# A change to a kernel

A Trainium2 kernel in Tile for eight cores. Each change is traced through the code before it is run; then its result is given, and at the end why.

## The inputs

From the reference program:

~~~python
D_MODEL = 1024
BATCH = 1
SEQ = 1024
DEPTH = 2
GRID_W = 64
CTX_LEN = 256
N_FOURIER_GROUPS = 4
FOURIER_GROUP_DIM = D_MODEL // 8
FOURIER_WIDTH = N_FOURIER_GROUPS * FOURIER_GROUP_DIM
N_SGU_HEADS = 4
SGU_HEAD_DIM = D_MODEL // 8
SGU_WIDTH = N_SGU_HEADS * SGU_HEAD_DIM
CHUNK = 128
EVEN_IN_WIDTH = FOURIER_WIDTH + 2 * SGU_WIDTH
EVEN_OUT_WIDTH = FOURIER_WIDTH + SGU_WIDTH
NA_HEADS = 16
NA_HEAD_DIM = D_MODEL // NA_HEADS
WIN_H = 8
WIN_W = 16
D_FF = 2816
CONV_W = 3
N_MOD = 6
EPS = 1e-6
NEG_INF = -1e30
N_EVEN = (DEPTH + 1) // 2
N_ODD = DEPTH // 2
kernel_name = "hybrid_fourier_sgu_natten_dit"
_drawn_inputs = setup_float32
def setup_float32(seed: int = 0) -> dict:
    key = jax.random.key(0)
    ks = jax.random.split(key, 24)
    nrm = jax.random.normal
    D = D_MODEL
    return {
        "x": nrm(ks[0], (BATCH, SEQ, D), jnp.float32),
        "c": nrm(ks[1], (BATCH, D), jnp.float32),
        "ctx": nrm(ks[2], (BATCH, CTX_LEN, D), jnp.float32),
        "c_ctx": nrm(ks[3], (D,), jnp.float32),
        "norm1_g": 1.0 + 0.1 * nrm(ks[4], (DEPTH, D), jnp.float32),
        "norm2_g": 1.0 + 0.1 * nrm(ks[5], (DEPTH, D), jnp.float32),
        "ada_w": 0.5 * D ** -0.5 * nrm(ks[6], (DEPTH, D, N_MOD * D), jnp.float32),
        "ada_b": 0.02 * nrm(ks[7], (DEPTH, N_MOD * D), jnp.float32),
        "even_w_in": D ** -0.5 * nrm(ks[8], (N_EVEN, D, EVEN_IN_WIDTH), jnp.float32),
        "even_w_s": CHUNK ** -0.5 * nrm(ks[9], (N_EVEN, N_SGU_HEADS, CHUNK, CHUNK), jnp.float32),
        "even_b_s": 1.0 + 0.1 * nrm(ks[10], (N_EVEN, N_SGU_HEADS, CHUNK), jnp.float32),
        "even_w_out": EVEN_OUT_WIDTH ** -0.5 * nrm(ks[11], (N_EVEN, EVEN_OUT_WIDTH, D), jnp.float32),
        "odd_w_qkv": D ** -0.5 * nrm(ks[12], (N_ODD, D, 3 * D), jnp.float32),
        "odd_q_g": 1.0 + 0.1 * nrm(ks[13], (N_ODD, NA_HEAD_DIM), jnp.float32),
        "odd_k_g": 1.0 + 0.1 * nrm(ks[14], (N_ODD, NA_HEAD_DIM), jnp.float32),
        "odd_rpb": 0.1 * nrm(ks[15], (N_ODD, NA_HEADS, 2 * WIN_H - 1, 2 * WIN_W - 1), jnp.float32),
        "odd_w_o": D ** -0.5 * nrm(ks[16], (N_ODD, D, D), jnp.float32),
        "ffn_w_up": D ** -0.5 * nrm(ks[17], (DEPTH, D, 2 * D_FF), jnp.float32),
        "ffn_conv_w": CONV_W ** -0.5 * nrm(ks[18], (DEPTH, CONV_W, D_FF), jnp.float32),
        "ffn_conv_b": 0.02 * nrm(ks[19], (DEPTH, D_FF), jnp.float32),
        "ffn_w_down": D_FF ** -0.5 * nrm(ks[20], (DEPTH, D_FF, D), jnp.float32),
    }
def setup_float32(seed=0):
    import zlib
    import numpy as np
    out = dict(_drawn_inputs(seed))
    spreads = {}
    factors = {'ctx': 2.769,
     'even_b_s': 3.456,
     'odd_q_g': 8.0,
     'odd_k_g': 8.0,
     'odd_rpb': 29.066,
     'ffn_conv_b': 8.0}
    for name, (base, spread) in spreads.items():
        noise = np.random.default_rng([zlib.crc32(name.encode()), seed]).standard_normal(out[name].shape)
        drawn = base * np.exp(spread * noise) if base else spread * noise
        out[name] = __import__('jax').numpy.asarray(drawn.astype(out[name].dtype))
    for name, factor in factors.items():
        out[name] = (out[name] * factor).astype(out[name].dtype)
    return out
def setup_inputs():
    return {k: jnp.asarray(v).astype(jnp.bfloat16) for k, v in setup_float32(0).items()}
~~~

## The kernel

This version passes the check below. Parts that the changes do not touch are left out, as marked.

~~~python
import math
from contextlib import ExitStack
import ml_dtypes
import numpy as np
import concourse.bass as bass
from concourse import mybir
from concourse.kernels.custom_comms.operand import DstId, remote_transfer
from concourse.libnrt import (
    PhysicalAddress,
    get_dma_mask_from_physical,
    logical_to_physical_core_id,
)
BF = mybir.dt.bfloat16
# ... lines 14 to 31 left out
OFFB = [0, 8, 24, 32]
ROW0 = [0, 4]
def host_tables():
    bf = ml_dtypes.bfloat16
    t = {}
    t["ident"] = np.eye(128, dtype=np.float32).astype(bf)
    a = np.arange(128)
    ang = 2 * np.pi * np.outer(a, a) / 128
    t["cs128"] = (np.concatenate([np.cos(ang), np.sin(ang)], 1) / math.sqrt(128)).astype(bf)
# ... lines 41 to 43 left out
    t["dftl"] = full.transpose(0, 2, 1, 3, 4).reshape(2, 128, 4 * 2 * 512).astype(bf).copy()
# ... lines 45 to 47 left out
    t["dftc"] = np.stack([np.cos(ang) / 16.0, -np.sin(ang) / 16.0], 1).reshape(2, 128, 512).astype(bf).copy()
# ... lines 49 to 83 left out
    t["nmask"] = nm.reshape(8, 128, 384).transpose(1, 0, 2).astype(bf).copy()
# ... lines 85 to 87 left out
def kernel(tc, ins, outs):
    nc = tc.nc
    T = {k: nc.inline_tensor(v, name="tbl_" + k) for k, v in host_tables().items()}
    with (
# ... lines 92 to 94 left out
        tc.tile_pool(name="dr", bufs=1, space=bass.MemoryType.DRAM) as dr,
    ):
        with tc.manual_schedule(engines={mybir.EngineType.Activation}):
            body(tc, nc, ins, outs, T, sb, wk, pp, dr)
def body(tc, nc, ins, outs, T, sb, wk, pp, dr):
    def big(name):
        return pp.tile([128, 1024], F32, name=name, tag="big", bufs=3)
    def sm(name, dt=F32):
        return pp.tile([128, 512 if dt == F32 else 1024], dt, name=name, tag="sm", bufs=2)
    cur = [None]
    def tl(shape, dt, name, **kw):
        return cur[0].tile(shape, dt, name=name, **kw)
    def tp(shape, dt, name, **kw):
        return sb.tile(shape, dt, name=name, **kw)
    def after(inst, gate, sync=True):
        if gate is not None:
            c = mybir.DependencyClass.Sync if sync else mybir.DependencyClass.NoSync
            tc.add_manual_dep(inst.ins, gate.ins.name, mybir.DependencyInfo(c, mybir.DependencyReason.DATA), reason="order of loads")
        return inst
    spm = ExitStack()
    spm.enter_context(tc.manual_schedule(engines={mybir.EngineType.SP}))
    mm = nc.tensor.matmul
    pid = nc.sync.partition_id()
    par = pid % 2
    pr = pid // 2
    vpar = nc.vector.partition_id() % 2
    hown0 = tp([128, 8, 166], BF, "hown0", tag="hown")
    hpar0 = tp([128, 8, 166], BF, "hpar0", tag="hpar0")
    rv0 = tp([128, 2, 164], F32, "rv0")
    rs0 = tp([128, 8, 162], BF, "rs0")
    xT = tp([128, 8, 164], F32, "xT", tag="xT")
# ... lines 126 to 138 stand in the diff
    v2 = tl([66, 128], BF, "v2")
    vb = tl([97, 128], BF, "vb")
    ident = tp([128, 128], BF, "ident")
    nc.scalar.dma_start(out=vC[0:8, :], in_=ins["c"][0].rearrange("(k p) -> k p", p=128))
    nc.scalar.dma_start(out=vC[8:16, :], in_=ins["c_ctx"][:].rearrange("(k p) -> k p", p=128))
    nc.scalar.dma_start(out=ident[:], in_=T["ident"][:, :])
    def load_ada(i, gate=None):
        src = ins["ada_w"][i].rearrange("(k p) n -> p k n", p=128)
        ts = tp([128, 8, 256], BF, f"adas{i}", tag="adas")
        tr = tp([128, 8, 512], BF, f"adar{i}", tag="adar")
        def do_s(gate=None):
            after(nc.sync.dma_start(out=ts[:], in_=src[:, :, bass.ds(pid * 256, 256)]), gate)
        def do_r(gate=None):
            for h in range(2):
                after(nc.sync.dma_start(out=tr[:, 4 * h:4 * h + 4, :], in_=src[:, 4 * h:4 * h + 4, bass.ds(pid * 512 + 2048, 512)]), gate)
        return (ts, tr), do_s, do_r
    adaw = [None, None]
    adaw[0], do_s, do_r = load_ada(0)
    do_s()
    xhf = tl([128, 5, 1024], BF, "xhf", tag="xhf")
    for i in range(4):
        nc.sync.dma_start(out=xhf[:, i, :], in_=ins["x"][0][bass.ds(par * 512 + i * 128, 128), :])
# ... lines 161 to 164 left out
    def load_sq(name, src, ks, t=None, gate=None):
# ... lines 166 to 168 left out
        for k in ks:
            after(nc.sync.dma_start(out=t[:, k:k + 2, :], in_=s[:, k:k + 2, :]), gate)
        return t
    def wup_tile(i, j0):
        pool, tag, bufs = (sb, "wupa", 2) if j0 < 4 else (wupb[0], "wupb", 4)
        return pool.tile([128, 8, 2, 256], BF, name=f"wup{i}_{j0}", tag=tag, bufs=bufs)
    def load_up(i, j0, gate=None):
# ... lines 176 to 178 left out
        for gv in range(2):
            after(nc.sync.dma_start(out=t[:, :, gv, 0:n], in_=s[:, :, bass.ds(par * 1408 + gv * 2816 + j0 * 128, n)]), gate)
# ... lines 181 to 189 left out
    mhalf = tp([128, 5], F32, "mhalf")
    nc.gpsimd.memset(mhalf[:], -0.5)
    epst = tp([128, 1], F32, "epst")
    nc.gpsimd.memset(epst[:], EPS)
    front = ExitStack()
    front.enter_context(tc.manual_schedule(engines={mybir.EngineType.PE, mybir.EngineType.DVE}))
# ... lines 196 to 198 left out
    pC = sm("pC", BF)
    nc.scalar.preload_act_table_set("silu_and_others")
    nc.tensor.transpose(pC[:, 0:16], vC[:], ident[0:16, 0:16])
# ... lines 202 to 204 left out
    cctx = ExitStack()
    cc = cctx.enter_context(tc.collective(replica_groups=G8, shared_outs=[b[:] for b in shared], sems=9))
    sems = list(cc.sems)
    def pair_send(sem, dst, src):
        for arm in tc.SwitchCoreId([mybir.EngineType.Pool], n=128):
# ... lines 210 to 219 left out
    def exch(dst, src):
        sem = sems.pop()
        pair_send(sem, dst, src)
        cc.wait_inc(sem, 16, acquire=[dst])
    def bcast(dst, src):
        sem = sems.pop()
        inc = cc.remote_dma_broadcast_einops(dst, src, remote_sem=sem, repeat="R p f -> S p R f")
        return cc.wait_inc(sem, inc, acquire=[dst])
    def a2a(dst, src):
        sem = sems.pop()
        inc = cc.remote_dma_broadcast_einops(dst, src, remote_sem=sem, rearrange="R p S f -> S p R f")
        return cc.wait_inc(sem, inc, acquire=[dst])
    mods = [tp([128, 2, 48], F32, f"mod{i}") for i in range(2)]
    As = [[tp([128, 2, 8], F32, f"A{i}_{n}") for n in range(2)] for i in range(2)]
    def warm(p, t, n):
        for _ in range(n):
            mm(p[:, 0:512], lhsT=ones[:], rhs=t[:, 0, 0:512] if t.shape[2] >= 512 else t[:, 0:2, :].rearrange("p a b -> p (a b)"), start=True, stop=True)
    def ada_mm(i, part, mloc, o):
        nm, base = (2, 0) if part == 0 else (4, 2)
        p = sm(f"pada{i}{part}")
        for m in range(nm):
            for k in range(8):
                mm(p[:, 2 * m:2 * m + 2], lhsT=adaw[i][part][:, k, m * 128:(m + 1) * 128], rhs=svec[:, k, :], start=(k == 0), stop=(k == 7))
        return nc.scalar.copy(mloc[:, o:o + nm, :], p[:, 0:2 * nm].rearrange("p (m v) -> p m v", v=2))
    def ada_put(i, part, e):
        nm, base = (2, 0) if part == 0 else (4, 16)
        b = vec0[:, 32 + 48 * i + base:32 + 48 * i + base + 8 * nm].rearrange("p (r m) -> p r m", r=8)
        for v in range(2):
            o = mods[i][:, v, base:base + 8 * nm].rearrange("p (r m) -> p r m", r=8)
            nc.vector.tensor_tensor(o, e.rearrange("p r (m v) -> p r m v", v=2)[:, :, :, v], b, op=ALU.add)
    def ada_A(i, n):
        a = As[i][n]
        sc = mods[i][:, :, 8 + 24 * n:16 + 24 * n]
        g = vec0[:, 16 * n + 8 * i:8 + 16 * n + 8 * i]
        nc.vector.tensor_scalar(a[:], sc, 1.0, None, op0=ALU.add)
        return nc.vector.tensor_tensor(a[:], a[:], g.unsqueeze(1).to_broadcast([128, 2, 8]), op=ALU.mult)
# ... lines 256 to 260 left out
    mls_done = ada_mm(0, 0, mls, 0)
    bcast(e0s[:], mls[:].rearrange("p m v -> p (m v)"))
    after(nc.sync.dma_start(out=xhf[:, 4, :], in_=ins["ctx"][0][bass.ds(par * 128, 128), :]), mls_done)
    win = tl([128, 8, 3, 128], BF, "win")
    wsrc = ins["even_w_in"][0].rearrange("(k p) n -> p k n", p=128)
    for i in (2, 0, 1):
        nc.sync.dma_start(out=win[:, :, i, :], in_=wsrc[:, :, bass.ds(pr * 128 + i * 512, 128)])
    cs128 = tl([128, 256], BF, "cs128")
    nc.sync.dma_start(out=cs128[:], in_=T["cs128"][:, :])
# ... lines 270 to 272 left out
    for i in range(2):
        nc.sync.dma_start(out=dftl[:, 2 * i:2 * i + 2], in_=T["dftl"][bass.ds(par, 1), :, i * 2048:(i + 1) * 2048].rearrange("a p (c b n) -> (a p) c b n", b=2, c=2))
    dftc = tl([128, 2, 256], BF, "dftc")
    nc.sync.dma_start(out=dftc[:], in_=T["dftc"][bass.ds(par, 1), :, :].rearrange("a p (b n) -> (a p) b n", b=2))
    ws = tl([128, 128], BF, "ws")
    nc.sync.dma_start(out=ws[:], in_=ins["even_w_s"][0][0])
    masks = tp([128, 24], F32, "masks")
    nc.sync.dma_start(out=masks[:], in_=T["masks"][bass.ds(pid, 1), :, :].rearrange("a p n -> (a p) n"))
# ... lines 281 to 286 left out
    wout = load_sq("wout", ins["even_w_out"][0], (4, 6))
    xo = tl([128, 1024], BF, "xo")
    nc.sync.dma_start(out=xo[:], in_=ins["x"][0][bass.ds(pid * 128, 128), :])
    xc = tl([36, 1024], BF, "xc")
    for r0, src in ((0, ins["ctx"][0][bass.ds((pid * 32 + 255) % 256, 1), :]), (1, ins["ctx"][0][bass.ds(pid * 32, 32), :]), (33, ins["ctx"][0][bass.ds((pid * 32 + 32) % 256, 1), :]),
                    (34, ins["x"][0][bass.ds((pid * 128 + 1023) % 1024, 1), :]), (35, ins["x"][0][bass.ds((pid * 128 + 128) % 1024, 1), :])):
# ... lines 293 to 295 left out
    junk = [wk.tile([128, 1024], BF, name="junk", tag="qrr") for _ in range(2)]
    def rows_pow(a, b):
        nc.gpsimd.tensor_scalar(rst[:, a:b], ss[:, a:b], EPS, None, op0=ALU.add)
        nc.gpsimd.tensor_tensor(rst[:, a:b], rst[:, a:b], mhalf[:, a:b], op=ALU.pow)
    def row_sq(i):
        nc.scalar.activation(junk[i % 2][:], xhf[:, i, :], AF.Square, scale=1.0 / 32, accum_out=ss[:, i:i + 1])
    hT = tl([128, 8, 640], BF, "hT")
    A0 = As[0]
    ptx = {}
    def x_trans(i):
        p = ptx[i] = sm("ptx", BF)
        for k in range(8):
            nc.tensor.transpose(p[:, k * 128:(k + 1) * 128], xhf[:, i, k * 128:(k + 1) * 128], ident[:])
    def x_evac(i):
        p3 = ptx[i][:].rearrange("p (k n) -> p k n", n=128)
        o = hT[:, :, i * 128:(i + 1) * 128]
        if i < 4:
# ... lines 313 to 319 stand in the diff
    for i in range(3):
        x_trans(i)
        x_evac(i)
    pv0 = sm("pv0", BF)
    nc.tensor.transpose(pv0[:, 0:32], v0[:], ident[0:32, 0:32])
    nc.tensor.transpose(pv0[:, 32:129], vb[:], ident[0:97, 0:97])
    nc.vector.tensor_copy(vec0[:], pv0[:, 0:129])
    bscol = vec0[:, 128:129]
    ada_put(0, 0, e0s[:])
    ada_A(0, 0)
    x_trans(3)
    x_evac(3)
    x_trans(4)
    warm(pu, adaw[0][0], 4)
    shc = tl([128, 8, 2], BF, "shc")
    for v in range(2):
        nc.vector.tensor_copy(shc[:, :, v], sh(0, 0, v))
    wsc = tl([128, 8, 3, 128], BF, "wsc")
    def w_scale(i, eng):
        eng.tensor_tensor(wsc[:, :, i, :], win[:, :, i, :], A0[0][:, 0, :].unsqueeze(2).to_broadcast([128, 8, 128]), op=ALU.mult)
    w_scale(2, nc.vector)
    x_evac(4)
    w_scale(1, nc.vector)
    def in_rows(p, i_):
        for i0, i1, w in ((0, 4, wsc), (4, 5, win)):
            for k in range(8):
                for i in range(i0, i1):
                    mm(p[:, i * 128:(i + 1) * 128], lhsT=hT[:, k, i * 128:(i + 1) * 128], rhs=w[:, k, i_, :], start=(k == 0 and i == i0), stop=(k == 7), skip_group_check=True)
    bcol = tl([128, 3, 2], F32, "bcol")
    bfc = tl([128, 2], BF, "bfc")
    dgb = tl([128, 4, 128], BF, "dgb")
    brow = tl([128, 4, 128], F32, "brow")
    def shift_col(i):
        p = sm("pbc")
        for k in range(8):
            mm(p[:, 0:2], lhsT=win[:, k, i, :], rhs=shc[:, k, :], start=(k == 0), stop=(k == 7))
        if i == 0:
            nc.scalar.copy(bfc[:], p[:, 0:2])
        else:
            nc.scalar.copy(bcol[:, i, :], p[:, 0:2])
    def shift_dg(i):
        for v in range(2):
            nc.gpsimd.tensor_scalar(dgb[:, 2 * i - 2 + v, :], ident[:], bcol[:, i, v:v + 1], 1.0, op0=ALU.mult, op1=ALU.mult)
    def shift_row(i):
        p = sm("pbr")
        o = slice(2 * i - 2, 2 * i)
        mm(p[:, 0:256], lhsT=ones[:], rhs=dgb[:, o, :].rearrange("p a b -> p (a b)"), start=True, stop=True)
        nc.scalar.copy(brow[:, o, :].rearrange("p a b -> p (a b)"), p[:, 0:256])
    with tc.manual_schedule(engines={mybir.EngineType.Pool}):
        rows_pow(0, 2)
        rows_pow(2, 4)
        rows_pow(4, 5)
        shift_col(2)
        shift_dg(2)
        w_scale(0, nc.gpsimd)
        shift_col(1)
# ... lines 376 to 383 stand in the diff
        for i in range(5):
            nc.vector.scalar_tensor_tensor(ra[:, i, :], p[:, i * 128:(i + 1) * 128], rst[:, i:i + 1], brow[:, 2 * i_ - 2 + (i == 4), :], op0=ALU.mult, op1=ALU.add)
        nc.scalar.activation(o, fs[:, 0:640], AF.Gelu_apprx_tanh)
# ... lines 387 to 414 stand in the diff
        for i in range(i0, i0 + n):
            if i0 == 2:
# ... lines 417 to 429 stand in the diff
    for i in range(4):
# ... lines 431 to 455 stand in the diff
    for q in range(2):
# ... lines 457 to 483 stand in the diff
    nc.scalar.copy(xT[:, :, 1:129], p[:].rearrange("p (k n) -> p k n", n=128))
    p = sm("pxc", BF)
    for k in range(8):
        nc.tensor.transpose(p[:, k * 36:(k + 1) * 36], xc[:, k * 128:(k + 1) * 128], ident[0:36, 0:36])
    pk_ = p[:, 0:288].rearrange("p (k n) -> p k n", n=36)
    nc.scalar.copy(xT[:, :, 130:164], pk_[:, :, 0:34])
    nc.scalar.copy(xT[:, :, 0:1], pk_[:, :, 34:35])
    nc.scalar.copy(xT[:, :, 129:130], pk_[:, :, 35:36])
    p = sm("pv1", BF)
    nc.tensor.transpose(p[:, 0:24], v1[:, :], ident[0:24, 0:24])
    nc.tensor.transpose(p[:, 32:98], v2[:, :], ident[0:66, 0:66])
    nc.scalar.copy(vec1[:], p[:, 0:24])
# ... lines 496 to 507 stand in the diff
        p = sm("pst" + nm)
        for k in range(8):
            mm(p[:, 0:W], lhsT=ones[:], rhs=sq[:, k, :], start=(k == 0), stop=(k == 7))
        if col:
            for k in range(8):
                mm(p[:, W:W + 1], lhsT=sq[:, k, 0:128], rhs=ones[:, 0:1], start=(k == 0), stop=(k == 7))
            W += 1
        lv = wk.tile([128, 164], F32, name="lv", tag="lv", bufs=1)
        nc.scalar.activation(lv[:, 0:W], p[:, 0:W], AF.Ln, bias=epst[:], scale=1.0 / 1024)
        for dst, a, b in outs_:
            done = nc.scalar.activation(dst, lv[:, a:b], AF.Exp, scale=-0.5)
        return done
    def halo_fix(dst, nsh, k0, k1, cols):
        for c, mc, v in cols:
            nc.vector.scalar_tensor_tensor(dst[:, k0:k1, c], dst[:, k0:k1, c], masks[:, mc:mc + 1], nsh[:, v, mc - 2, k0:k1], op0=ALU.mult, op1=ALU.add)
    def make_nsh(i, nm):
        nsh = tp([128, 2, 2, 8], F32, nm)
        for v in range(2):
            for e in range(2):
                nc.gpsimd.tensor_scalar(nsh[:, v, e, :], sh(i, 1, v), masks[:, 20 + e:21 + e], -1.0, op0=ALU.mult, op1=ALU.mult)
        return nsh
    def proj_res(i, w, a, W, segs, x, h, hp, rv, nsh, cols, nm, nwarm, ks=((0, 1, 2, 3), (4, 5, 6, 7)), between=None):
        nv = len(segs)
        sq = tl([128, 8, W], BF, "sq" + nm, tag="sq")
        for v in range(nv):
            nc.gpsimd.tensor_copy(h[:, :, W + v], sh(i, 1, v))
        P = [sm("py" + nm), sm("py" + nm), big("py" + nm), big("py" + nm)]
        def half(m0, kk):
            p = P[m0 // 2]
            for m in (m0, m0 + 1):
                c = (m - m0) * W
                for k in kk:
                    mm(p[:, c:c + W], lhsT=w[:, k, m * 128:(m + 1) * 128], rhs=a[:, k, :], start=(k == ks[0][0] and m == m0), stop=(k == ks[1][-1]), skip_group_check=True)
        if nwarm:
            warm(big("warm" + nm), w, nwarm)
        for m0 in range(0, 8, 2):
            half(m0, ks[0])
        if between:
# ... lines 546 to 563 stand in the diff
        exch(rv[:, 1, :], rv[:, 0, :])
    seg0 = [(0, 130, 0, 0), (130, 164, 1, 130)]
    x1 = xT
    wup0 = [load_up(0, j0, aT_done) for j0 in (0, 2)]
    adaw[1], ada1_s, ada1_r = load_ada(1)
    zp = tl([30, 128], BF, "zp")
    nc.gpsimd.memset(zp[:], 0.0)
    nc.sync.dma_start(out=zp[:, 48:79], in_=ins["odd_rpb"][0].rearrange("h d c -> (h d) c"))
    z2 = tl([128, 736], BF, "z2")
    nc.gpsimd.memset(z2[:], 0.0)
    scr1 = dr.tile([30, 128], BF, name="scr1")
    nc.sync.dma_start(out=scr1[:], in_=zp[:])
    scr2 = dr.tile([128, 736], BF, name="scr2")
    nc.sync.dma_start(out=scr2[:], in_=z2[:])
    s2 = scr2[:]
    s1_ = scr1[:]
    for h in range(2):
        for B in range(4):
            base = s1_.offset + h * 15 * 128 + 48 + OFFB[B] - 16 * B + 15
# ... lines 583 to 589 stand in the diff
    cctx.close()
    s1a.close()
    wupb = [None]
    s1b = ExitStack()
    wb = ExitStack()
    wupb[0] = wb.enter_context(tc.sbuf_pool(name="wupb", bufs=1, reuse_waits="tile"))
    s2a = wb.enter_context(tc.sbuf_pool(name="s2a", bufs=1, reuse_waits="tile"))
    hall = [s2a.tile([128, 8, 2, 160], BF, name=f"hall{i}", tag=f"hall{i}") for i in range(4)]
    rvall = s2a.tile([128, 8, 161], F32, name="rvall")
    xbr = s2a.tile([128, 8, 16], F32, name="xbr")
    rO = s2a.tile([128, 8, 130], BF, name="rO")
    hpar1 = s2a.tile([128, 8, 131], BF, name="hpar1")
    rv1 = s2a.tile([128, 2, 130], F32, name="rv1")
    rs1 = s2a.tile([128, 1024], BF, name="rs1")
    shared = [e0[1], rs0] + hall + [rvall, xbr, rO, hpar1, rv1]
    cur[0] = s1b.enter_context(tc.sbuf_pool(name="s1b", bufs=1, reuse_waits="tile"))
    def ffn_up(i, W, segs, hown, hpar, rv, wup, act, hook, hook_own=None):
        nv = len(segs)
# ... lines 608 to 610 left out
        nc.vector.tensor_tensor(w3[:], vec2[:, 33 * i:33 * i + 11], vec2[:, 33 * i + 11:33 * i + 22], op=ALU.add)
        nc.vector.tensor_tensor(w3[:], w3[:], vec2[:, 33 * i + 22:33 * i + 33], op=ALU.add)
        def part(j, b):
            h = (hown, hpar)[b]
            p = P[j]
            for gv in range(2):
                o = gv * 512 + b * WW
                for k in range(8):
                    last = mm(p[:, o:o + WW], lhsT=wup[j // 2][:, k, gv, (j % 2) * 128:(j % 2) * 128 + 128], rhs=h[:, k, :], start=(k == 0), stop=(k == 7))
            return last
        pend = []
        def evac(j):
# ... lines 623 to 628 left out
            nc.vector.tensor_scalar(bb[:, 0:nv], p[:, W:WW], w3[:, j:j + 1], cb, op0=ALU.mult, op1=ALU.add)
            nc.vector.tensor_copy(bb[:, 2:2 + nv], p[:, 512 + W:512 + WW])
            T_ = wk.tile([128, 2, W], F32, name="Tt", tag="wA", bufs=3)
            nc.vector.tensor_tensor(T_[:], gp[:, :, 0:W], rv[:], op=ALU.mult)
            t = wk.tile([128, 2, W - 2], F32, name="ct", tag="qrr")
            nc.scalar.mul(t[:], T_[:, :, 0:W - 2], w_[0])
            U = wk.tile([128, 2, W - 2], BF, name="Ut", tag="wC")
            nc.vector.tensor_tensor(U[:], vp[:, :, 1:W - 1], rv[:, :, 1:W - 1], op=ALU.mult)
            nc.vector.scalar_tensor_tensor(t[:], T_[:, :, 1:W - 1], w_[1], t[:], op0=ALU.mult, op1=ALU.add)
            nc.vector.scalar_tensor_tensor(t[:], T_[:, :, 2:W], w_[2], t[:], op0=ALU.mult, op1=ALU.add)
# ... lines 639 to 641 left out
        def fin(j, t, U, bb):
            s = wk.tile([128, 2, W - 2], BF, name="st", tag="wD")
            for a, b, v in segs:
                nc.scalar.activation(s[:, :, a:b], t[:, :, a:b], AF.Silu, bias=bb[:, v:v + 1])
                if j == 10:
                    nc.vector.scalar_tensor_tensor(act[:, j, :, a:b], U[:, :, a:b], bb[:, 2 + v:3 + v], s[:, :, a:b], op0=ALU.add, op1=ALU.mult)
                else:
                    nc.scalar.activation(U[:, :, a:b], U[:, :, a:b], AF.Identity, bias=bb[:, 2 + v:3 + v])
            if j < 10:
                nc.gpsimd.tensor_tensor(act[:, j], U[:], s[:], op=ALU.mult)
# ... lines 652 to 655 left out
        for j in range(11):
            P[j] = big(f"pup{i}")
# ... lines 658 to 668 left out
    bias = tp([128, 2, 8, 384], BF, "bias")
# ... lines 670 to 672 left out
    def build_bias(gate_):
        for h in range(2):
            for R in range(2):
                for B in range(4):
                    base = s2.offset + (h * 4 + B) * 16 * 736 + (11 - 4 * R) * 32
                    src = bass.AP(s2.tensor, base, [[736, 16], [-32, 8], [1, 384]])
                    after(nc.sync.dma_start(out=bias[:, h, R * 4 + B, :], in_=src), gate_)
    def load_masks(gate_):
        after(nc.sync.dma_start(out=sel, in_=T["sel"][:, :].rearrange("p (b e n) -> p b e n", b=4, e=2)), gate_)
        after(nc.sync.dma_start(out=nmask, in_=T["nmask"][:, :, :]), gate_)
    wqkv = tp([128, 8, 3, 128], BF, "wqkv")
    blk = tp([128, 128], BF, "blk")
    def hook_own(j, last):
        if j == 1:
# ... lines 687 to 692 left out
            for i in range(3):
                after(nc.sync.dma_start(out=wqkv[:, :, i, :], in_=s[:, :, bass.ds(pid * 128 + i * 1024, 128)]), last)
# ... lines 695 to 697 left out
    def hook0(j, last):
        if j == 8:
            ada_mm(1, 0, ml1, 0)
            ada_mm(1, 1, ml1, 2)
            bcast(e0[1][:], ml1[:].rearrange("p m v -> p (m v)"))
# ... lines 703 to 708 left out
    cc = cctx.enter_context(tc.collective(replica_groups=G8, shared_outs=[b[:] for b in shared], sems=22))
    sems[:] = list(cc.sems)
    ffn_up(0, 164, [(0, 130, 0), (130, 162, 1)], hown0, hpar0, rv0, wup0, act0, hook0, hook_own)
# ... lines 712 to 718 left out
    nc.gpsimd.tensor_tensor(shd[:], sh(1, 0, 1), sh(1, 0, 0), op=ALU.subtract)
    nc.gpsimd.tensor_copy(shb[:], shd[:].unsqueeze(2).to_broadcast([128, 8, 128]))
# ... lines 721 to 723 left out
    hqt = tp([128, 8, 160], BF, "hq", tag="hpar0")
    hq = [hqt[:, 2 * i:2 * i + 2, :] for i in range(4)]
    sq = tl([128, 8, 162], BF, "sqb", tag="sq")
    A1 = As[1]
    def dn_send(m0):
        f = lambda t: t[:, m0:m0 + 2, :].rearrange("p a b -> p (a b)")
        exch(f(rs0), f(ps0))
    def dn_recv(m0):
        for m in (m0, m0 + 1):
            for s0, s1, v, _ in seg1:
                nc.vector.scalar_tensor_tensor(x2[:, m, s0:s1], rs0[:, m, s0:s1], gate(0, 1, v)[:, m:m + 1], x1[:, m, s0 + 1:s1 + 1], op0=ALU.mult, op1=ALU.add)
            for a, b, v, oa in ((0, 128, 0, 0), (130, 162, 1, 128)):
                nc.scalar.activation(hq[m // 2][:, m % 2, oa:oa + b - a], x2[:, m, a:b], AF.Identity, scale=A1[0][:, v, m:m + 1])
            nc.gpsimd.tensor_tensor(sq[:, m, :], x2[:, m, :], x2[:, m, :], op=ALU.mult)
        i = m0 // 2
        bcast(hall[i][:].rearrange("p r a b -> p r (a b)"), hq[i].rearrange("p a b -> p (a b)"))
    D = {}
    def dn_mm(m0, b, js):
        if (m0, b) not in D:
            D[m0, b] = big("pdn0p") if b else sm("pdn0o")
        p = D[m0, b]
        for m in (m0, m0 + 1):
            c = (m - m0) * 162
            for j in js:
                mm(p[:, c:c + 162], lhsT=wdn0[:, j, m * 128:(m + 1) * 128], rhs=act0[:, j, b, :], start=(j == 0 and m == m0), stop=(j == 10), skip_group_check=True)
        if js[-1] == 10 and b:
            nc.scalar.copy(ps0[:, m0:m0 + 2, :], p[:, 0:324].rearrange("p (m w) -> p m w", m=2))
        elif js[-1] == 10:
            for m in (m0, m0 + 1):
                c = (m - m0) * 162
                for s0, s1, v, _ in seg1:
                    nc.vector.scalar_tensor_tensor(x1[:, m, s0 + 1:s1 + 1], p[:, c + s0:c + s1], gate(0, 1, v)[:, m:m + 1], x1[:, m, s0 + 1:s1 + 1], op0=ALU.mult, op1=ALU.add)
    with tc.manual_schedule(engines={mybir.EngineType.PE}):
        for js in (range(8), range(8, 9)):
            for m0, b in ((0, 1), (0, 0), (2, 1)):
                dn_mm(m0, b, js)
        for m0 in range(0, 8, 2):
            for b in (1, 0):
                dn_mm(m0, b, range(9, 11) if m0 + 1 - b < 2 else range(11))
            dn_send(m0)
            if m0:
                dn_recv(m0 - 2)
    dn_recv(6)
    pb = sm("pb")
    for i in range(2):
        for k in range(8):
            mm(pb[:, 2 * i:2 * i + 2], lhsT=wqkv[:, k, i, :], rhs=sh1[:, k, :], start=(k == 0), stop=(k == 7))
    for k in range(8):
        mm(pb[:, 4:6], lhsT=wqkv[:, k, 2, :], rhs=sh1[:, k, :], start=(k == 0), stop=(k == 7))
    for k in range(8):
        mm(pb[:, 128:256], lhsT=shb[:, k, :], rhs=wqkv[:, k, 2, :], start=(k == 0), stop=(k == 7))
# ... lines 775 to 779 left out
    ordered = ExitStack()
    ordered.enter_context(tc.manual_schedule(engines={mybir.EngineType.PE, mybir.EngineType.DVE}))
    pk, pkc, pq = big("pk"), sm("pkc"), big("pq")
    def qk_mm(k):
        hh = hall[k // 2][:, :, k % 2, :]
        st, sp = (k == 0), (k == 7)
        for a in range(2):
            mm(pk[:, a * 512:(a + 1) * 512], lhsT=wqkv[:, k, 1, :], rhs=hh[:, 4 * a:4 * a + 4, 0:128], start=st, stop=sp)
        mm(pkc[:, 0:256], lhsT=wqkv[:, k, 1, :], rhs=hh[:, :, 128:160], start=st, stop=sp)
        for a in range(2):
            mm(pq[:, a * 512:(a + 1) * 512], lhsT=wqkv[:, k, 0, :], rhs=hh[:, 4 * a:4 * a + 4, 0:128], start=st, stop=sp)
    for k in range(4):
        qk_mm(k)
    st_done = fm_stats(sq, 162, "b", [(rvq[:, 0:128], 0, 128), (rvq[:, 128:161], 130, 163)], col=True)
    rv_sent = bcast(rvall[:], rvq[:])
# ... lines 795 to 797 left out
    bcast(xbr[:], xb[:].rearrange("p k e -> p (k e)"))
    for k in range(4, 8):
        qk_mm(k)
    s1b.close()
    s2_ = ExitStack()
    cur[0] = s2_.enter_context(tc.sbuf_pool(name="s2", bufs=1, reuse_waits="tile"))
# ... lines 804 to 810 left out
    pvv = big("pvv")
    def v_mm(*Rs):
        for R in Rs:
            for k in range(8):
                mm(pvv[:, R * 128:(R + 1) * 128], lhsT=hall[k // 2][:, R, k % 2, 0:128], rhs=wqkv[:, k, 2, :], start=(k == 0), stop=(k == 7))
    Vw = [None] * 4
    def v_win(B):
        Vw[B] = tl([128, 4, 128], BF, f"Vw{B}", tag=f"Vw{B}")
        p = sm("pvw")
        for e in range(2):
            mm(p[:, 0:512], lhsT=sel[:, B, e, :], rhs=vsb[:].rearrange("p (i e) d -> p e i d", e=2)[:, e], start=(e == 0), stop=(e == 1))
        nc.scalar.copy(Vw[B][:].rearrange("p i d -> p (i d)"), p[:, 0:512])
    gq, gk = vec1[:, 22:23], vec1[:, 23:24]
    gqk = tl([128, 1], F32, "gqk")
    nc.vector.scalar_tensor_tensor(gqk[:], gq, 0.125, gk, op0=ALU.mult, op1=ALU.mult)
    def add_mask(h, R):
        nc.vector.tensor_tensor(bias[:, h, 4 * R:4 * R + 4, :], bias[:, h, 4 * R:4 * R + 4, :], nmask[:, 4 * R:4 * R + 4, :], op=ALU.add)
# ... lines 828 to 830 left out
    rl = lambda a: rvall[:, 4 * a:4 * a + 4, 0:128]
    segs = [(pkc, 0, 256, bqk[:, 3:4], 1024, rvall[:, :, 128:160]), (pk, 0, 512, bqk[:, 2:3], 0, rl(0)), (pk, 512, 512, bqk[:, 2:3], 512, rl(1)),
            (pq, 0, 512, bqk[:, 0:1], None, rl(0)), (pq, 512, 512, bqk[:, 0:1], None, rl(1))]
    Q = {}
    def sA(i):
        ps, a, n, b_, o, rvv = segs[i]
        kr = wk.tile([128, 512], F32, name="kr", tag="wA", bufs=3)
        r_ = rvv.shape[1]
        Q["inst"] = nc.vector.tensor_tensor(kr[:, 0:n].rearrange("p (r c) -> p r c", r=r_), ps[:, a:a + n].rearrange("p (r c) -> p r c", r=r_), rvv, op=ALU.mult)
        sq_ = wk.tile([128, 512], BF, name="qsq", tag="wC")
        Q[i] = [kr, sq_, None]
    def sQ(i):
        kr, sq_, _ = Q[i]
        n, b_ = segs[i][2], segs[i][3]
        nc.scalar.activation(sq_[:, 0:n], kr[:, 0:n], AF.Square, bias=b_)
    def sG(i):
        kr = Q[i][0]
        nc.gpsimd.tensor_scalar(kr[:], kr[:], segs[i][3], gqk[:], op0=ALU.add, op1=ALU.mult)
    def sB(i):
        n = segs[i][2]
        p = sm("pqs")
        mm(p[:, 0:n], lhsT=blk[:], rhs=Q[i][1][:, 0:n], start=True, stop=True)
        rr = wk.tile([128, 512], F32, name="qrr")
        nc.scalar.activation(rr[:, 0:n], p[:, 0:n], AF.Ln, bias=epst[:], scale=1.0 / 64)
        nc.scalar.activation(rr[:, 0:n], rr[:, 0:n], AF.Exp, scale=-0.5)
        Q[i][2] = rr
    def sC(i):
        ps, a, n, b_, o, _ = segs[i]
        kr, _, rr = Q[i]
        if o is not None:
            nc.vector.scalar_tensor_tensor(kh[:, o:o + n], kr[:, 0:n], b_, rr[:, 0:n], op0=ALU.add, op1=ALU.mult)
        else:
            R = a // 512
            eng = nc.gpsimd if R else nc.vector
            v4 = lambda x: x.rearrange("p (r b c) -> p r b c", b=4, c=16)
            for B in range(4):
                eng.tensor_tensor(qh[:, R, B].rearrange("p c r -> p r c"), v4(kr[:])[:, :, B, :], v4(rr[:])[:, :, B, :], op=ALU.mult)
# ... lines 868 to 872 left out
    pool_order = ExitStack()
    pool_order.enter_context(tc.manual_schedule(engines={mybir.EngineType.Pool}))
    vsb = tl([128, 8, 128], BF, "vsb", tag="oT")
    def v_row(R0, R1):
        nc.vector.tensor_tensor(vsb[:, R0:R1, :], pvv[:, R0 * 128:R1 * 128].rearrange("p (r d) -> p r d", d=128), rvall[:, R0:R1, 160:161].to_broadcast([128, R1 - R0, 128]), op=ALU.mult)
# ... lines 878 to 893 left out
    prc = sm("prc")
    for a in range(2):
        mm(prc[:, a:1 + a], lhsT=rvc[0:1, a * 128:(a + 1) * 128], rhs=onef[:], start=True, stop=True)
# ... lines 897 to 962 left out
    def a_pv(j):
        R, B, _ = units[2 * j]
# ... lines 965 to 977 left out
    def a_oT(j, po):
        R, B, _ = units[2 * j]
# ... lines 980 to 999 left out
        for e, col, m0 in ((1, 0, 4), (0, 129, 12)):
# ... lines 1001 to 1058 left out
    def hook1(j, last):
        nonlocal cc
        if j == 5:
            tail["g"] = [tp([128, 8, 512], BF, f"gat{i}", tag="wupa", bufs=2) for i in range(2)]
            cctx.close()
            cc = cctx.enter_context(tc.collective(replica_groups=G8, shared_outs=[rs1[:]] + [g[:] for g in tail["g"]], sems=6))
# ... lines 1065 to 1098 left out
    with tc.manual_schedule(engines={mybir.EngineType.PE, mybir.EngineType.DVE}):
# ... lines 1100 to 1123 left out
~~~

## The check

Each version is built for the chip and then run in the instruction-level simulator with its race detector on. The run must end, and the outputs must be finite and agree with the reference within bounds. A version can fail by a data race, a semaphore race, a deadlock, NaN or inf, wrong values, a read of memory that it has not written, or a refusal by the build. The simulator fills memory that was never written with NaN and refuses most reads of bytes that still belong to an earlier tile. Tile gives a tile its slot at its first write; tiles of one tag take their slots in the order in which the code first writes them, while other ready work may be reordered; a deadlock over slots is found when the kernel is built.

## Change 1, to the kernel above

~~~diff
--- before.py
+++ after.py
@@ -126,13 +126,11 @@
     e0 = [None, tp([128, 8, 12], F32, "e0_1")]
     s1a = ExitStack()
     cur[0] = s1a.enter_context(tc.sbuf_pool(name="s1a", bufs=1))
-    rFl = tl([128, 8, 130], BF, "rFl")
-    rFc = tl([128, 8, 34], BF, "rFc")
-    rGl = tl([128, 8, 130], BF, "rGl")
-    rGc = tl([128, 8, 34], BF, "rGc")
+    rF = tl([128, 8, 164], BF, "rF")
+    rG = tl([128, 8, 164], BF, "rG")
     e0s = tl([128, 8, 4], F32, "e0s")
     e0r = tl([128, 8, 8], F32, "e0r")
-    shared = [e0s, e0r, rFl, rFc, rGl, rGc, hpar0, rv0]
+    shared = [e0s, e0r, rF, rG, hpar0, rv0]
     vC = tl([16, 128], BF, "vC")
     v0 = tl([32, 128], BF, "v0")
     v1 = tl([24, 128], BF, "v1")
@@ -313,7 +311,7 @@
             nc.vector.tensor_copy(o, p3)
         else:
             nc.vector.tensor_tensor(o, p3, A0[0][:, 1, :].unsqueeze(2).to_broadcast([128, 8, 128]), op=ALU.mult)
-    pf, pv, pu = big("pf"), big("pv"), big("pu")
+    pv, pu, pf = big("pv"), big("pu"), big("pf")
     for i in range(5):
         row_sq(i)
     warm(pu, adaw[0][0], 2)
@@ -376,8 +374,6 @@
         shift_dg(1)
     in_rows(pv, 2)
     shift_row(2)
-    in_rows(pu, 1)
-    shift_row(1)
     fs = tl([128, 2560], F32, "fs", tag="xhf")
     ra = fs[:, 0:640].rearrange("p (a b) -> p a b", b=128)
     def row_act(p, i_, o):
@@ -387,28 +383,40 @@
     vg = fs[:, 640:1280].rearrange("p (a b) -> p a b", b=128)
     row_act(pv, 2, fs[:, 640:1280])
     vsq = tl([128, 128], F32, "vsq")
+    vsd = tl([128, 128], F32, "vsd")
     vss = tl([128, 5], F32, "vss")
     vr = tl([128, 5], F32, "vr")
+    in_rows(pu, 1)
+    shift_row(1)
+    shift_col(0)
+    wsT = tl([128, 128], BF, "wsT")
+    p = sm("pws", BF)
+    nc.tensor.transpose(p[:, 0:128], ws[:], ident[:])
     for i in range(5):
-        nc.scalar.activation(vsq[:], vg[:, i, :], AF.Square, accum_out=vss[:, i:i + 1])
+        if i % 2:
+            nc.vector.scalar_tensor_tensor(vsd[:], vg[:, i, :], 1.0, vg[:, i, :], op0=ALU.mult, op1=ALU.mult, accum_out=vss[:, i:i + 1])
+        else:
+            nc.scalar.activation(vsq[:], vg[:, i, :], AF.Square, accum_out=vss[:, i:i + 1])
+    nc.scalar.copy(wsT[:], p[:, 0:128])
     uR = fs[:, 1280:1920]
     row_act(pu, 1, uR)
     nc.vector.tensor_scalar(vss[:], vss[:], 1.0 / 128, EPS, op0=ALU.mult, op1=ALU.add)
-    nc.gpsimd.tensor_tensor(vr[:], vss[:], mhalf[:], op=ALU.pow)
     vc = tl([128, 640], BF, "vc")
     nc.vector.tensor_tensor(vc[:].rearrange("p (a b) -> p a b", b=128), vg[:], vr[:].unsqueeze(2).to_broadcast([128, 5, 128]), op=ALU.mult)
-    wsT = tl([128, 128], BF, "wsT")
-    p = sm("pws", BF)
-    nc.tensor.transpose(p[:, 0:128], ws[:], ident[:])
-    nc.scalar.copy(wsT[:], p[:, 0:128])
     for a, b, w in ((0, 512, wsc), (512, 640, win)):
         for k in range(8):
             mm(pf[:, a:b], lhsT=w[:, k, 0, :], rhs=hT[:, k, a:b], start=(k == 0), stop=(k == 7))
     fT = tl([128, 640], BF, "fT", tag="fT")
     nc.scalar.copy(fT[:], pf[:, 0:640])
+    pS = big("pS")
+    warm(pS, adaw[0][0], 4)
+    p = sm("pcF")
+    mm(p[:, 0:2], lhsT=cs128[:, 0:128], rhs=bfc[:], start=True, stop=True)
+    cF = tl([128, 2], F32, "cF")
+    nc.scalar.mul(cF[:], p[:, 0:2], 8.0)
     fcs = tl([128, 5, 256], BF, "fcs")
-    def ch_dft(i0):
-        p = sm("pdc")
+    pF = big("pF")
+    def ch_dft(i0, p):
         n = min(2, 5 - i0)
         for i in range(i0, i0 + n):
             mm(p[:, (i - i0) * 256:(i - i0 + 1) * 256], lhsT=fT[:, i * 128:(i + 1) * 128], rhs=cs128[:], start=True, stop=True)
@@ -417,13 +425,13 @@
                 nc.vector.tensor_scalar(fcs[:, i, :], p[:, (i - i0) * 256:(i - i0 + 1) * 256], rst[:, i:i + 1], None, op0=ALU.mult)
             else:
                 nc.scalar.mul(fcs[:, i, :], p[:, (i - i0) * 256:(i - i0 + 1) * 256], rst[:, i:i + 1])
-    ch_dft(0)
-    ch_dft(2)
-    ch_dft(4)
-    shift_col(0)
-    pS = big("pS")
+    ch_dft(0, sm("pdc"))
+    ch_dft(2, sm("pdc"))
+    ch_dft(4, pF[:, 512:1024])
     for a, b in ((0, 512), (512, 640)):
         mm(pS[:, a:b], lhsT=wsT[:], rhs=vc[:, a:b], start=True, stop=True)
+    mlr = tl([128, 4, 2], F32, "mlr")
+    ada_mm(0, 1, mlr, 0)
     gR = tl([128, 640], BF, "gR")
     nc.vector.scalar_tensor_tensor(gR[:], pS[:, 0:640], bscol, uR, op0=ALU.add, op1=ALU.mult)
     pFs = sm("pFs")
@@ -431,25 +439,18 @@
         mm(pFs[:, 0:512], lhsT=fcs[:, i, 128:256], rhs=dftl[:, i, 1, :], start=(i == 0), stop=(i == 3))
     S_ = fs[:, 1920:2432]
     nc.scalar.copy(S_, pFs[:, 0:512])
-    Fl = tl([128, 8, 130], BF, "Fl")
-    Fc = tl([128, 8, 34], BF, "Fc")
-    Gl = tl([128, 10, 130], BF, "Gl")
-    Gc = tl([128, 10, 34], BF, "Gc")
-    for t in (Fl, Fc, Gl, Gc):
-        nc.gpsimd.memset(t[:], 0.0)
+    nc.vector.scalar_tensor_tensor(S_[:, 0:1], cF[:, 0:1], 2.0, S_[:, 0:1], op0=ALU.mult, op1=ALU.add)
+    Fx = tl([128, 8, 164], BF, "Fx")
+    Gx = tl([128, 10, 164], BF, "Gx")
+    parts = ((0, 128, 0), (130, 32, 512))
     pG = sm("pG", BF)
     for i in range(5):
         nc.tensor.transpose(pG[:, i * 128:(i + 1) * 128], gR[:, i * 128:(i + 1) * 128], ident[:])
-    for t, w, base in ((Gl, 128, 0), (Gc, 32, 512)):
-        n = 4 * w
-        s4 = lambda x: x.rearrange("p (s w) -> p s w", w=w)
+    for o, w, base in parts:
         own = bass.ds(vpar * 4 + 1, 4)
-        nc.vector.tensor_copy(t[:, own, 1:w + 1], s4(pG[:, base:base + n]))
-        nc.vector.tensor_copy(t[:, bass.ds(vpar * 4 + 2, 4), 0:1], t[:, own, w:w + 1])
-        gG = nc.vector.tensor_copy(t[:, bass.ds(vpar * 4, 4), w + 1:w + 2], t[:, own, 1:2])
-    a2a(rGl[:], Gl[:, 1:9, :])
-    a2a(rGc[:], Gc[:, 1:9, :])
-    pF = big("pF")
+        nc.vector.tensor_copy(Gx[:, own, o + 1:o + w + 1], pG[:, base:base + 4 * w].rearrange("p (s w) -> p s w", w=w))
+        nc.vector.tensor_copy(Gx[:, bass.ds(vpar * 4 + 2, 4), o:o + 1], Gx[:, own, o + w:o + w + 1])
+        nc.vector.tensor_copy(Gx[:, bass.ds(vpar * 4, 4), o + w + 1:o + w + 2], Gx[:, own, o + 1:o + 2])
     for i in range(4):
         mm(pF[:, 0:512], lhsT=fcs[:, i, 0:128], rhs=dftl[:, i, 0, :], start=(i == 0), stop=(i == 3))
     pFc = sm("pFc")
@@ -457,27 +458,25 @@
         mm(pFc[:, 0:256], lhsT=fcs[:, 4, q * 128:(q + 1) * 128], rhs=dftc[:, q, :], start=(q == 0), stop=(q == 1))
     for i in range(4):
         mm(pFc[:, 256:257], lhsT=fcs[:, i, 0:128], rhs=alt[:], start=(i == 0), stop=(i == 3))
-    mm(pFc[:, 258:260], lhsT=cs128[:, 0:128], rhs=bfc[:], start=True, stop=True)
-    cF = tl([128, 2], F32, "cF")
-    nc.scalar.mul(cF[:], pFc[:, 258:260], 8.0)
-    nc.vector.scalar_tensor_tensor(S_[:, 0:1], cF[:, 0:1], 2.0, S_[:, 0:1], op0=ALU.mult, op1=ALU.add)
-    nc.vector.tensor_tensor(Fl[:, 0:4, 1:129], pF[:, 0:512].rearrange("p (s w) -> p s w", w=128), S_[:].rearrange("p (s w) -> p s w", w=128), op=ALU.add)
+    nc.vector.tensor_tensor(Fx[:, 0:4, 1:129], pF[:, 0:512].rearrange("p (s w) -> p s w", w=128), S_.rearrange("p (s w) -> p s w", w=128), op=ALU.add)
     def rev(a, start, dims):
         return bass.AP(a.tensor, a.offset + start, [list(a.ap[0])] + dims)
-    nc.vector.tensor_tensor(Fl[:, 4, 2:129], rev(pF[:, 0:512], 511, [[-1, 127]]), rev(S_, 511, [[-1, 127]]), op=ALU.subtract)
-    nc.vector.tensor_tensor(Fl[:, 5:8, 1:129], rev(pF[:, 0:512], 384, [[-128, 3], [-1, 128]]), rev(S_, 384, [[-128, 3], [-1, 128]]), op=ALU.subtract)
-    nc.scalar.copy(Fl[:, 4, 1:2], pFc[:, 256:257])
-    nc.scalar.copy(Fc[:, :, 1:33], pFc[:, 0:256].rearrange("p (s w) -> p s w", w=32))
-    nc.scalar.activation(Fc[:, 0, 1:2], pFc[:, 0:1], AF.Identity, bias=cF[:, 1:2])
-    for t, w in ((Fl, 128), (Fc, 32)):
-        nc.gpsimd.tensor_copy(t[:, 1:8, 0:1], t[:, 0:7, w:w + 1])
-        gF = nc.gpsimd.tensor_copy(t[:, 0:7, w + 1:w + 2], t[:, 1:8, 1:2])
-    a2a(rFl[:], Fl[:])
-    a2a(rFc[:], Fc[:])
+    nc.vector.tensor_tensor(Fx[:, 4, 2:129], rev(pF[:, 0:512], 511, [[-1, 127]]), rev(S_, 511, [[-1, 127]]), op=ALU.subtract)
+    nc.vector.tensor_tensor(Fx[:, 5:8, 1:129], rev(pF[:, 0:512], 384, [[-128, 3], [-1, 128]]), rev(S_, 384, [[-128, 3], [-1, 128]]), op=ALU.subtract)
+    nc.scalar.copy(Fx[:, 4, 1:2], pFc[:, 256:257])
+    nc.scalar.copy(Fx[:, :, 131:163], pFc[:, 0:256].rearrange("p (s w) -> p s w", w=32))
+    nc.scalar.activation(Fx[:, 0, 131:132], pFc[:, 0:1], AF.Identity, bias=cF[:, 1:2])
+    with tc.manual_schedule(engines={mybir.EngineType.Pool}):
+        for t in (Fx, Gx):
+            nc.gpsimd.memset(t[:], 0.0)
+        nc.gpsimd.tensor_tensor(vr[:], vss[:], mhalf[:], op=ALU.pow)
+        bcast(e0r[:], mlr[:].rearrange("p m v -> p (m v)"))
+        a2a(rG[:], Gx[:, 1:9, :])
+        for o, w, _ in reversed(parts):
+            nc.gpsimd.tensor_copy(Fx[:, 1:8, o:o + 1], Fx[:, 0:7, o + w:o + w + 1])
+            gF = nc.gpsimd.tensor_copy(Fx[:, 0:7, o + w + 1:o + w + 2], Fx[:, 1:8, o + 1:o + 2])
+        a2a(rF[:], Fx[:])
     load_sq("wout", ins["even_w_out"][0], (0, 2), t=wout, gate=gF)
-    mlr = tl([128, 4, 2], F32, "mlr")
-    ada_mm(0, 1, mlr, 0)
-    bcast(e0r[:], mlr[:].rearrange("p m v -> p (m v)"))
     p = sm("pxo", BF)
     for k in range(8):
         nc.tensor.transpose(p[:, k * 128:(k + 1) * 128], xo[:, k * 128:(k + 1) * 128], ident[:])
@@ -496,12 +495,10 @@
     nc.scalar.copy(vec2[:], p[:, 32:98])
     nc.scalar.preload_act_table_set("natural_log_exp_and_others")
     aT = tl([128, 8, 164], BF, "aT")
-    def fold(o, rl, rc):
-        vl = rl[:].rearrange("p (g e) f -> p g e f", e=2)
-        vcx = rc[:].rearrange("p (g e) f -> p g e f", e=2)
-        nc.vector.tensor_tensor(aT[:, o:o + 4, 0:130], vl[:, :, 0, :], vl[:, :, 1, :], op=ALU.add)
-        return nc.vector.tensor_tensor(aT[:, o:o + 4, 130:164], vcx[:, :, 0, :], vcx[:, :, 1, :], op=ALU.add)
-    aT_done = fold(4, rGl, rGc)
+    def fold(o, r):
+        v = r[:].rearrange("p (g e) f -> p g e f", e=2)
+        return nc.vector.tensor_tensor(aT[:, o:o + 4, :], v[:, :, 0, :], v[:, :, 1, :], op=ALU.add)
+    aT_done = fold(4, rG)
     ada_put(0, 1, e0r[:])
     ada_A(0, 1)
     def fm_stats(sq, W, nm, outs_, col=False):
@@ -546,18 +543,26 @@
             between()
         for m0 in range(0, 8, 2):
             half(m0, ks[1])
+        f = lambda t, m0: t[:, m0:m0 + 4, :].rearrange("p a b -> p (a b)")
         for m0 in range(0, 8, 2):
             p = P[m0 // 2]
             for m in (m0, m0 + 1):
                 c = (m - m0) * W
                 for s0, s1, v, _ in segs:
                     nc.vector.scalar_tensor_tensor(x[:, m, s0:s1], p[:, c + s0:c + s1], gate(i, 0, v)[:, m:m + 1], x[:, m, s0:s1], op0=ALU.mult, op1=ALU.add)
-                    nc.scalar.activation(h[:, m, s0:s1], x[:, m, s0:s1], AF.Identity, scale=As[i][1][:, v, m:m + 1])
-                nc.gpsimd.tensor_tensor(sq[:, m, :], x[:, m, :], x[:, m, :], op=ALU.mult)
+                nc.scalar.activation(h[:, m, segs[0][0]:segs[0][1]], x[:, m, segs[0][0]:segs[0][1]], AF.Identity, scale=As[i][1][:, 0, m:m + 1])
+                if m % 4 == 3:
+                    nc.scalar.activation(sq[:, m, :], x[:, m, :], AF.Square)
+                else:
+                    nc.gpsimd.tensor_tensor(sq[:, m, :], x[:, m, :], x[:, m, :], op=ALU.mult)
             if m0 in (2, 6):
-                halo_fix(h, nsh, m0 - 2, m0 + 2, cols)
-                f = lambda t: t[:, m0 - 2:m0 + 2, :].rearrange("p a b -> p (a b)")
-                exch(f(hp), f(h))
+                q0 = m0 - 2
+                for s0, s1, v, _ in segs[1:]:
+                    nc.vector.tensor_tensor(h[:, q0:q0 + 4, s0:s1], x[:, q0:q0 + 4, s0:s1], As[i][1][:, v, q0:q0 + 4].unsqueeze(2).to_broadcast([128, 4, s1 - s0]), op=ALU.mult)
+            if m0 in (4, 6):
+                q0 = 0 if m0 == 4 else 4
+                halo_fix(h, nsh, q0, q0 + 4, cols)
+                exch(f(hp, q0), f(h, q0))
         fm_stats(sq, W, nm, [(rv[:, 0, :], 0, W)])
         for c, mc, v in cols:
             nc.vector.tensor_scalar(rv[:, 0, c:c + 1], rv[:, 0, c:c + 1], masks[:, mc:mc + 1], masks[:, mc + 18:mc + 19], op0=ALU.mult, op1=ALU.add)
@@ -583,7 +588,7 @@
             src = bass.AP(s1_.tensor, base, [[128, 15], [-1, 16], [1, 32]])
             dst = bass.AP(s2.tensor, s2.offset + (h * 4 + B) * 16 * 736 + 4 * 32, [[32, 15], [736, 16], [1, 32]])
             nc.sync.dma_start(out=dst, in_=src)
-    proj_res(0, wout, aT, 164, seg0, x1, hown0, hpar0, rv0, make_nsh(0, "nsh0"), [(0, 2, 0), (129, 3, 0), (130, 2, 1), (163, 3, 1)], "a", 4, ks=((4, 5, 6, 7), (0, 1, 2, 3)), between=lambda: fold(0, rFl, rFc))
+    proj_res(0, wout, aT, 164, seg0, x1, hown0, hpar0, rv0, make_nsh(0, "nsh0"), [(0, 2, 0), (129, 3, 0), (130, 2, 1), (163, 3, 1)], "a", 4, ks=((4, 5, 6, 7), (0, 1, 2, 3)), between=lambda: fold(0, rF))
     front.close()
     spm.close()
     nc.scalar.preload_act_table_set("silu_and_others")
~~~

### Trace

1. Hunks in order.
 - Receive tiles: rFl, rFc, rGl, rGc become rF, rG, [128,8,164] BF in s1a; `shared` follows.
 - `big` creation order becomes pv, pu, pf.
 - in_rows(pu, 1) and shift_row(1) move after row_act(pv, ...).
 - vsd is new; odd squares go to DVE with accum_out; shift_col(0) and the wsT transpose move up. `nc.gpsimd.tensor_tensor(vr[:], ...)` is removed from its place.
 - pS, cF and pF move up, a warm and the pcF tile are new; ch_dft takes its PSUM tile as an argument.
 - mlr and ada_mm(0, 1) move up.
 - Fl/Fc and Gl/Gc become Fx [128,8,164] and Gx [128,10,164]; their memsets leave this place.
 - A Pool block now ends the section: memsets, the vr pow, bcast, two a2a, edge copies.
 - fold takes one tile. proj_res: context columns scaled on DVE, some squares on ACT, halo_fix and exch of the first half one trip later.

2. Receive tiles. Old bytes per partition: 2·8·(130+34)·2 = 5248; new: 2·8·164·2 = 5248. Growth is zero here. Column map: 0:130 is x with halos, 130:164 is ctx with halos, which matches aT's 164 columns. `parts` gives o = 0, w = 128 (columns 0, 1..128, 129) and o = 130, w = 32 (130, 131..162, 163). All indices lie inside 164.

3. Semaphores. Old pops from nine: bcast e0s, four a2a, bcast e0r, two exch of h, one exch of rv, nine in all. New pops: 1 + 2 + 1 + 3 = 7. Two are left unused, and nothing printed requires all to be popped. Each wait has its own semaphore, so no two of these transfers share one.

4. Slots of `big`, bufs = 3. First writes: warm(pu) comes before in_rows(pv), and the creation order now names pv first. Is that a slot trap? Slots come at first write: pu, pv, pf take three free slots, so no tile waits. Then pS by `warm(pS, ...)` needs one released: pu or pv, whose last readers are row_act(pu) and row_act(pv), both earlier in the code. pF, first written by ch_dft(4, pF[:, 512:1024]), takes the next one. No cycle is visible.

5. pF banks. pF is 1024 fp32, two 2 KiB banks. ch_dft(4): n = min(2, 1) = 1, columns 512..767, second bank. The later `mm(pF[:, 0:512]...)` uses the first bank, so its start flag does not clear the other group. The evacuation by scalar reads 512..767 only. Closed. pS after warm: the warm group is finished and the new one sets start on k = 0 of one matmul.

6. `sm` with two slots: p (pws), then pcF, two pdc, pada01, pFs, pG, pFc. Is pws still held when pcF wants a slot? pws is read by `nc.scalar.copy(wsT[:], p[:, 0:128])`, which stands before the pcF matmul. Each tile's reader stands before the second-next first write, except pFs, whose copy into S_ immediately follows it. Closed.

7. cF. `nc.scalar.mul(cF[:], p[:, 0:2], 8.0)` writes it from bfc, which shift_col(0) wrote earlier. S_[:, 0:1] gets its addition before the Fx additions read S_. Order of writes is right.

8. Row statistics. vss columns 0, 2, 4 come from ACT and 1, 3 from DVE, all five written. `nc.vector.tensor_scalar(vss[:], vss[:], 1.0 / 128, EPS, ...)` follows. The next printed instruction is
 `nc.vector.tensor_tensor(vc[:]..., vg[:], vr[:].unsqueeze(2)..., op=ALU.mult)`.
 Who writes vr before that read? The only writer printed is `nc.gpsimd.tensor_tensor(vr[:], vss[:], mhalf[:], op=ALU.pow)`, and it now stands in the Pool block far below. vr is a fresh `tl([128, 5], F32, "vr")` in pool s1a, with no earlier write. The hunk prints the whole stretch from the vr tile to the vc read apart from the bodies of the helpers called in it, none of which writes vr; row_act(pu)'s writes go to uR and ra. So no write to vr precedes the read.

9. Could the Pool block reach back? Dependencies are found from the access history as each instruction is traced, so a write traced later is a write-after-read with respect to the vc read. manual_schedule fixes the order of Pool's own queue; nothing printed shows it turning a later write into the source of an earlier read. In the earlier Pool block, rows_pow stands before rst's readers in row_act, so that use does not rely on reaching back. The pow is therefore ordered after vc, and vc reads vr bytes never written. On every schedule the read finds unwritten memory, which the simulator fills with NaN.

10. Memsets. `nc.gpsimd.memset(t[:], 0.0)` for Fx and Gx stands in the same block, after `nc.vector.tensor_copy(Gx[:, own, ...])` and the four Fx writers. By the same rule it is a write-after-write that follows them, so both tiles would be zeroed before a2a sends them. Also, `Gx[:, bass.ds(vpar * 4 + 2, 4), o:o + 1]` reads only Gx[:, own, o+w], written one line above, so those reads are fine. The edge copies on Pool then copy zeros. The result would be rF and rG made of zeros with a finite but wrong aT, even if vr were good.

11. Chain after vc. pS takes vc, gR takes pS, pG takes gR, Gx takes pG. Gx is then overwritten by the memset, so a NaN in vc need not show in an output; the read itself comes first.

12. bcast of e0r: mlr is written by ada_mm(0, 1) above the block; ada_put(0, 1, e0r[:]) follows. adaw[0][1] loading is in left-out lines. Ordering of mlr is right. gF is the last Pool copy and gates the wout load; a legal edge to an earlier instruction.

13. proj_res. Trip m0 = 0: h columns 0:130, m 0..1. m0 = 2: DVE writes h[:, 0:4, 130:164] for the context with As[i][1][:, 1, 0:4]. m0 = 4: halo_fix on 0..4 and exch. m0 = 6: context of 4..8, halo_fix, exch of 4..8. Every h column is written before the send: the shift columns from W on by Pool ahead of the trips, 0:130 by ACT for m 0..3 by trip 2, context by trip 2. With one segment, segs[1:] is empty and no column is missed. Closed.

14. Weighing. Two faults share the Pool block: vr is read before any write, and Fx and Gx are cleared after being filled. The vr read is met first, in front of the transfers of the Pool block, and on every schedule. A builder that rejects a tile read before its first write is possible, but no printed line shows such a check. The forecast is a read of memory never written, with wrong values next in line.

Verdict before the run: it reads memory that it has not written, or goes out of bounds (chance of passing: 4 in 100).

### Result

The version read memory that it had not written, or went out of bounds.

~~~text
concourse.bass_interp.WorkerFailure: Worker process crashed during simulation: 1 (exit code 1), 2 (exit code 1), 3 (exit code 1), 4 (exit code 1), 5 (exit code 1), 6 (exit code 1), 7 (exit code 1), 8 (exit code 1)
Worker 1 raised RuntimeError: Attempt to read data for sbuf tensor vr_405 (id: 64) accessed memory that's uninitialized
(The other workers' errors are in this exception's `raised`, and on stderr.)
~~~

## Trying a fix

Steps 8 and 9 found the read, step 10 the same slip in the memsets. The uninitialized tile `vr_405` is `vr`: the `vc` multiplication is traced before its only writer, the `pow`. Both `pow` and memsets must precede their dependents; moving just those suffices, leaving Pool's transfer order alone.

~~~diff
--- before.py
+++ after.py
@@ -402,4 +402,5 @@
     row_act(pu, 1, uR)
     nc.vector.tensor_scalar(vss[:], vss[:], 1.0 / 128, EPS, op0=ALU.mult, op1=ALU.add)
+    nc.gpsimd.tensor_tensor(vr[:], vss[:], mhalf[:], op=ALU.pow)
     vc = tl([128, 640], BF, "vc")
     nc.vector.tensor_tensor(vc[:].rearrange("p (a b) -> p a b", b=128), vg[:], vr[:].unsqueeze(2).to_broadcast([128, 5, 128]), op=ALU.mult)
@@ -443,4 +444,6 @@
     Fx = tl([128, 8, 164], BF, "Fx")
     Gx = tl([128, 10, 164], BF, "Gx")
+    for t in (Fx, Gx):
+        nc.gpsimd.memset(t[:], 0.0)
     parts = ((0, 128, 0), (130, 32, 512))
     pG = sm("pG", BF)
@@ -468,7 +471,4 @@
     nc.scalar.activation(Fx[:, 0, 131:132], pFc[:, 0:1], AF.Identity, bias=cF[:, 1:2])
     with tc.manual_schedule(engines={mybir.EngineType.Pool}):
-        for t in (Fx, Gx):
-            nc.gpsimd.memset(t[:], 0.0)
-        nc.gpsimd.tensor_tensor(vr[:], vss[:], mhalf[:], op=ALU.pow)
         bcast(e0r[:], mlr[:].rearrange("p m v -> p (m v)"))
         a2a(rG[:], Gx[:, 1:9, :])
~~~

The `pow` now follows the last write of `vss` and precedes the read of `vr`. Both memsets precede every write of `Fx` and `Gx`, so the data and the zero edge columns survive. No tile, byte or semaphore is added, and the `Pool` block still orders the three transfers. The remaining risk is a fault further on, in the reordered PSUM slots or in `proj_res`, that the first read hid; the recount finds none. Chance of passing: 85 in 100.

The patched version passed the check.

The run confirms that the `pow` before the `vc` multiply, with the memsets before the fills, cures the fault; the patched version was not run on a chip. Both moves were tested together, so neither is proven alone. The receive tiles, the merged sends and the other reorderings stay. What is given up is small: the memsets and the `pow` leave the Pool block, whose manual order now covers only the transfers and the edge copies.

## Why change 1 failed

In straight code Tile by itself makes a read depend only on a write traced before it: Tile finds dependencies from each tile's access history as the code is traced, and `manual_schedule` orders an engine's queue without pulling a later write ahead. Before the change, the `pow` and the memsets each stood in front of their dependents.

On a chip (not run) the multiply would take whatever bytes lay in `vr`, so the gated rows in Gx would be wrong. In this version the late memset would then zero them before `a2a` sends them, so the peers would get zeros; the harm of `vr` alone would reach them only with the memset in front of the fills.

The trace in hindsight. Steps 8 and 9 decided it, and the message names the tile that they name.

Step 2's bytes hold: 2·8·(130+34)·2 and 2·8·164·2 are both 5248. Step 3's counts, nine pops before and seven after, recount correctly.

Step 4's finding of no slot cycle is borne out: such a deadlock is found when the kernel is built, and this version was built and reached the simulation. Step 5 speaks of k = 0 for pS, but each of its two matmuls after the warm stands alone with `start=True`. Step 6 calls pFs an exception, but its copy into S_ also stands before the second-next first write, that of pFc. Step 12 rested on left-out lines for the weights' load.

Step 10's second fault, the late memset, was masked by the first; the patched version does not have it. Step 10 miscounts the writers of Fx in front of the block: there are six, three on DVE and three on ACT, not four, which does not change its conclusion. The patched version keeps what steps 5, 6 and 13 examined, and its pass agrees with their findings.

To carry over. When a write is moved, into a block that orders one engine's queue or elsewhere, check that it still stands in the code before every read that needs its value, and that a clear stands before the writes that it must not erase; such a block orders the queue as traced and does not make a later write the source of an earlier read.
